# A change to a kernel

A Trainium2 kernel in Tile for eight cores. Each change is traced through the code before it is run; then its result is given, and at the end why.

## The inputs

From the reference program:

~~~python
D_MODEL = 1024
BATCH = 1
SEQ = 1024
DEPTH = 2
GRID_W = 64
CTX_LEN = 256
N_MIXERS = 2
EPS = 1e-6
RET_HEADS = 4
RET_DK = 256
RET_DV = 512
RET_QK = RET_HEADS * RET_DK
RET_V = RET_HEADS * RET_DV
RET_IN = 2 * RET_QK + 2 * RET_V
RET_CHUNK = 128
ROPE_BASE = 10000.0
LRU_WIDTH = 1280
LRU_BLOCKS = 10
LRU_BW = LRU_WIDTH // LRU_BLOCKS
CONV_W = 4
LRU_C = 8.0
N_RET = (DEPTH + 1) // 2
N_LRU = DEPTH // 2
kernel_name = "hybrid_retention_rglru_prefix_dit"
_drawn_inputs = setup_float32
def setup_float32(seed: int = 0) -> dict:
    key = jax.random.key(0)
    ks = jax.random.split(key, 24)
    f32 = jnp.float32
    nrm = lambda k, shape, s: jax.random.normal(k, shape, f32) * s
    x = nrm(ks[0], (BATCH, SEQ, D_MODEL), 1.0)
    c = nrm(ks[1], (BATCH, D_MODEL), 1.0)
    ctx = nrm(ks[2], (BATCH, CTX_LEN, D_MODEL), 1.0)
    c_ctx = nrm(ks[3], (D_MODEL,), 1.0)
    mod_w = nrm(ks[4], (DEPTH, D_MODEL, 3 * D_MODEL), D_MODEL ** -0.5)
    mod_b = nrm(ks[5], (DEPTH, 3 * D_MODEL), 0.02)
    norm_pre = 1.0 + nrm(ks[6], (DEPTH, D_MODEL), 0.02)
    norm_post = 1.0 + nrm(ks[7], (DEPTH, D_MODEL), 0.02)
    ret_w_in = nrm(ks[8], (N_RET, D_MODEL, RET_IN), D_MODEL ** -0.5)
    base = jnp.log1p(-(2.0 ** (-5.0 - jnp.arange(RET_HEADS, dtype=f32))))
    ret_log_decay = base * (1.0 + nrm(ks[9], (N_RET, 2, RET_HEADS), 0.1))
    ret_gn = 1.0 + nrm(ks[10], (N_RET, RET_V), 0.02)
    ret_w_out = nrm(ks[11], (N_RET, RET_V, D_MODEL), RET_V ** -0.5)
    lru_w_in = nrm(ks[12], (N_LRU, D_MODEL, 2 * LRU_WIDTH), D_MODEL ** -0.5)
    lru_conv_w = nrm(ks[13], (N_LRU, CONV_W, LRU_WIDTH), CONV_W ** -0.5)
    lru_conv_b = nrm(ks[14], (N_LRU, LRU_WIDTH), 0.01)
    lru_w_a = nrm(ks[15], (N_LRU, 2, LRU_BLOCKS, LRU_BW, LRU_BW), LRU_BW ** -0.5)
    lru_b_a = nrm(ks[16], (N_LRU, 2, LRU_WIDTH), 0.01)
    lru_w_x = nrm(ks[17], (N_LRU, 2, LRU_BLOCKS, LRU_BW, LRU_BW), LRU_BW ** -0.5)
    lru_b_x = nrm(ks[18], (N_LRU, 2, LRU_WIDTH), 0.01)
    a_pow_c = jax.random.uniform(ks[19], (N_LRU, 2, LRU_WIDTH), f32, 0.9, 0.999)
    a_base = a_pow_c ** (1.0 / LRU_C)
    lru_lambda = jnp.log(a_base) - jnp.log1p(-a_base)
    lru_w_out = nrm(ks[20], (N_LRU, LRU_WIDTH, D_MODEL), LRU_WIDTH ** -0.5)
    return {"x": x, "c": c, "ctx": ctx, "c_ctx": c_ctx,
            "mod_w": mod_w, "mod_b": mod_b, "norm_pre": norm_pre, "norm_post": norm_post,
            "ret_w_in": ret_w_in, "ret_log_decay": ret_log_decay, "ret_gn": ret_gn, "ret_w_out": ret_w_out,
            "lru_w_in": lru_w_in, "lru_conv_w": lru_conv_w, "lru_conv_b": lru_conv_b,
            "lru_w_a": lru_w_a, "lru_b_a": lru_b_a, "lru_w_x": lru_w_x, "lru_b_x": lru_b_x,
            "lru_lambda": lru_lambda, "lru_w_out": lru_w_out}
def setup_float32(seed=0):
    import zlib
    import numpy as np
    out = dict(_drawn_inputs(seed))
    spreads = {}
    factors = {'norm_pre': 2.705,
     'norm_post': 4.145,
     'ret_gn': 15.896,
     'lru_conv_b': 5.751,
     'lru_b_a': 64.0,
     'lru_b_x': 46.96}
    for name, (base, spread) in spreads.items():
        noise = np.random.default_rng([zlib.crc32(name.encode()), seed]).standard_normal(out[name].shape)
        drawn = base * np.exp(spread * noise) if base else spread * noise
        out[name] = __import__('jax').numpy.asarray(drawn.astype(out[name].dtype))
    for name, factor in factors.items():
        out[name] = (out[name] * factor).astype(out[name].dtype)
    return out
def setup_inputs():
    return {k: jnp.asarray(v).astype(jnp.bfloat16) for k, v in setup_float32(0).items()}
~~~

## The kernel

This version passes the check below. Parts that the changes do not touch are left out, as marked.

~~~python
import math
import numpy as np
import ml_dtypes
from concourse import mybir, bass
from concourse.libnrt import (TRN2_NUM_CORES_PER_NODE as NODE, PhysicalAddress,
                              get_dma_mask_from_physical, logical_to_physical_core_id)
from concourse.kernels.custom_comms.operand import DstId, remote_transfer
BF = mybir.dt.bfloat16
F32 = mybir.dt.float32
ALU = mybir.AluOpType
AF = mybir.ActivationFunctionType
C8 = ("core_a", "core_b", "hbm")
# ... lines 13 to 19 stand in the diff
    "ON": "dn", "aa2": "dn",
# ... lines 21 to 27 stand in the diff
}
def input_shard_spec():
    return {
        "x": (None, C8, None),
        "ctx": (None, C8, None),
        "mod_w": (None, None, C8),
        "mod_b": (None, C8),
    }
# ... lines 36 to 41 stand in the diff
    ang = np.concatenate([(tok // 64)[:, None] * inv, (tok % 64)[:, None] * inv], -1)
    t = np.zeros((8, 128, 1024 + 128 + 8), np.float64)
    p = np.arange(128)
    for c in range(8):
        qh, q4 = c % 2, c % 4
        a = ang.reshape(8, 2, 64, 128)[:, qh].reshape(512, 128).T
# ... lines 48 to 57 left out
def _perm_table():
    pe = np.zeros((128, 2, 2, 128), np.float32)
    for f in range(2):
        for r in range(8):
            for a_ in range(16):
                pe[32 * (r % 4) + 16 * f + a_, f, r // 4, 16 * r + a_] = 1.0
    return pe.astype(ml_dtypes.bfloat16)
def kernel(tc, ins, outs):
    nc = tc.nc
    V, S, T, P = nc.vector, nc.scalar, nc.tensor, nc.gpsimd
    out = outs[0]
    import contextlib
    es = contextlib.ExitStack()
    with es:
        sbp = es.enter_context(tc.tile_pool(name="sb", bufs=1))
        class SB:
            def tile(self, shape, dt, name):
                return sbp.tile(shape, dt, name=name, tag=SHARE.get(name, name))
# ... lines 76 to 93 stand in the diff
        S.dma_start(out=vec0[16:22, :], in_=ins["mod_b"][:, :].rearrange("l (u p) -> (l u) p", p=128))
        xl = sb.tile([128, 1024], BF, name="xl")
# ... lines 96 to 105 stand in the diff
        ldb = sb.tile([128, 2], F32, name="ldb")
        P.dma_start(out=ldb[:].unsqueeze(2),
                    in_=ins["ret_log_decay"][0][:, bass.ds(head, 1)].partition_broadcast(128))
        ident = sb.tile([128, 128], BF, name="ident")
        P.memset(ident[:], 0.0)
        P.affine_select(out=ident[:], in_=ident[:], compare_op=ALU.not_equal, fill=1.0, base=0,
# ... lines 112 to 117 stand in the diff
        V.memset(qtr[:], 0.25)
        S.activation(out=wk.tile([128, 1], F32, name="warm")[:], in_=epsb[:], func=AF.Tanh)
        win = ins["ret_w_in"][0].rearrange("(k p) n -> p k n", p=128)
        wlin = ins["lru_w_in"][0].rearrange("(k p) n -> p k n", p=128)
        wo0 = ins["ret_w_out"][0].rearrange("(k p) n -> p k n", p=128)
        wo1 = ins["lru_w_out"][0]
        def gate(v):
            tc.keep_in_program_order(P.memset(v, 0.0))
        def wchunk(srcs, name, gated=False):
            t = wp.tile([128, 4096], BF, name=name, tag="w")
# ... lines 128 to 130 left out
            for src in srcs:
                n = src.shape[1] * src.shape[2]
                nc.sync.dma_start(out=t[:, o:o + n].rearrange("p (a b) -> p a b", a=src.shape[1]), in_=src)
                o += n
            return t
        def bcast(pairs, pat, kind="rearrange", after=None):
            dsts = [d for d, _ in pairs]
            with tc.collective(replica_groups=G8, shared_outs=dsts, sems=1) as cc:
                (r,) = cc.sems
                inc = 0
                for d, s_ in pairs:
                    inc += cc.remote_dma_broadcast_einops(d, s_, remote_sem=r, **{kind: pat})
# ... lines 143 to 154 stand in the diff
        actb = sb.tile([128, 8, 2], BF, name="actb")
        V.tensor_scalar(out=actb[:].rearrange("p k v -> p v k"), in0=act0[:], scalar1=0.5, scalar2=None, op0=ALU.mult)
        def mods(l, mw):
            ps = psB([128, 3, 2])
            for u in range(3):
                for k in range(8):
                    T.matmul(out=ps[:, u, :], lhsT=mw[:, k, 128 * u:128 * u + 128], rhs=actb[:, k, :],
                             start=(k == 0), stop=(k == 7))
            m = sb.tile([128, 3, 2], F32, name=f"mod{l}")
            V.tensor_tensor(out=m[:], in0=ps[:], in1=v0[:, 16 + 3 * l:19 + 3 * l].unsqueeze(2).broadcast_to([128, 3, 2]),
                            op=ALU.add)
            M = sb.tile([128, 24, 2], F32, name=f"MOD{l}")
            return M, m
        def mods_send(l, M, m, after=None):
            bcast([(M[:].rearrange("p (r u) v -> p r (u v)", r=8), m[:].rearrange("p u v -> p (u v)"))],
                  "R p f -> S p R f", "repeat", after)
        def mods_fin(l, M):
            a = sb.tile([128, 8, 2], F32, name=f"A{l}")
            V.scalar_tensor_tensor(out=a[:], in0=M[:, 8:16, :], scalar=1.0,
                                   in1=vv[:, 8 * l:8 * l + 8].unsqueeze(2).broadcast_to([128, 8, 2]),
                                   op0=ALU.add, op1=ALU.mult)
            A.append(a)
        A = []
        W = {}
        def ld_v():
            W["kq"] = wchunk([win[:, :, bass.ds(1024 + head * 256, 256)], win[:, :, bass.ds(head * 256, 256)]], "wkq", True)
            W["v"] = wchunk([win[:, :, bass.ds(2048 + head * 512, 512)]], "wv", True)
        M0, m0 = mods(0, mw0)
        mods_send(0, M0, m0, ld_v)
        bst = wk.tile([32, 2, 6], F32, name="bst")
        bag = wk.tile([32, 2], F32, name="bag")
# ... lines 186 to 206 stand in the diff
        V.tensor_scalar(out=xnc[:], in0=xc[:], scalar1=rr[0:32, 1:2], scalar2=None, op0=ALU.mult)
        xT = sb.tile([128, 8, 2, 80], BF, name="xT")
        HS = sb.tile([128, 4, 2, 8, 64], BF, name="HS")
        HSX = sb.tile([128, 4, 2, 8, 16], BF, name="HSX")
        HL = sb.tile([128, 8, 8, 64], BF, name="HL")
        HX = sb.tile([128, 8, 8, 16], BF, name="HX")
        def ld_rest():
            mw1 = sb.tile([128, 8, 384], BF, name="modw1")
            gate(mw1[0:1, 0, 0:1])
            nc.sync.dma_start(out=mw1[:], in_=ins["mod_w"][1].rearrange("(k p) n -> p k n", p=128))
            W["m1"] = mw1
            W["g"] = wchunk([win[:, :, bass.ds(4096 + head * 512, 512)]], "wg", True)
            W["o"] = [wchunk([wo0[:, 4 * i:4 * i + 4, :]], f"wo{i}", True) for i in range(2)]
        def wl(i):
            W.setdefault("l", []).append(wchunk([wlin[:, :, 512 * i:512 * i + 512]], f"wl{i}", True))
        def ld_o():
# ... lines 223 to 229 stand in the diff
                T.transpose(out=ps[:, j, 0:128], in_=xn[:, 128 * k:128 * k + 128], identity=ident[:])
                T.transpose(out=ps[:, j, 128:160], in_=xnc[:, 128 * k:128 * k + 128], identity=ident[0:32, 0:32])
            for j in range(4):
                k = 4 * g + j
                V.tensor_scalar(out=HS[:, 0, :, k, :], in0=ps[:, j, 0:128].rearrange("p (q a) -> p q a", q=2),
                                scalar1=A[0][:, k, 0:1], scalar2=M0[:, k, 0:1], op0=ALU.mult, op1=ALU.add)
                S.activation(out=HSX[:, 0, :, k, :], in_=ps[:, j, 128:160].rearrange("p (q a) -> p q a", q=2),
                             func=AF.Identity, scale=A[0][:, k, 1:2], bias=M0[:, k, 1:2])
# ... lines 238 to 246 stand in the diff
        V.tensor_scalar(out=lg[:], in0=ldb[:], scalar1=-1.0, scalar2=None, op0=ALU.mult)
        V.tensor_tensor(out=lg[:], in0=lg[:], in1=ldb[:], op=ALU.min)
        nlg = sb.tile([128, 2], F32, name="nlg")
        V.tensor_scalar(out=nlg[:], in0=lg[:], scalar1=-1.0, scalar2=None, op0=ALU.mult)
        TM = sb.tile([128, 2, 1024], BF, name="TM")
        io = sb.tile([128, 1024], F32, name="io")
        P.iota(io[:, 0:896].rearrange("p (t r a) -> p t r a", t=4, r=14), pattern=[[16, 4], [128, 14], [1, 16]], base=-768,
               channel_multiplier=0, allow_small_or_imprecise_dtypes=True)
        P.iota(io[:, 896:1024].rearrange("p (r a) -> p r a", r=8), pattern=[[32, 8], [1, 16]], base=0,
               channel_multiplier=0, allow_small_or_imprecise_dtypes=True)
        dm = sb.tile([128, 1280], F32, name="dm")
        dp = sb.tile([128, 1280], F32, name="dp")
        dn = sb.tile([128, 1280], F32, name="dn")
        def mask_o(o):
            for (a_, b_, sc) in ((0, 896, offs[:, o:o + 1]), (896, 1024, offs[:, 2 + o:3 + o])):
                V.tensor_scalar(out=dp[:, a_:b_], in0=io[:, a_:b_], scalar1=sc, scalar2=0.0, op0=ALU.add, op1=ALU.max)
                V.tensor_scalar(out=dn[:, a_:b_], in0=io[:, a_:b_], scalar1=sc, scalar2=0.0, op0=ALU.add, op1=ALU.min)
                V.tensor_scalar(out=dm[:, a_:b_], in0=io[:, a_:b_], scalar1=sc, scalar2=0.0, op0=ALU.add, op1=ALU.is_equal)
            S.activation(out=dp[:, 0:1024], in_=dp[:, 0:1024], func=AF.Exp, scale=lg[:, 0:1])
            S.activation(out=dn[:, 0:1024], in_=dn[:, 0:1024], func=AF.Exp, scale=nlg[:, 1:2])
# ... lines 267 to 279 stand in the diff
        wgb = sb.tile([128, 2, 2, 32], BF, name="wgb")
        for j, nm in enumerate(["lru_w_a", "lru_w_x"]):
            w = ins[nm][0]
            P.dma_start(out=wga[:, j].unsqueeze(2), in_=w[:, bass.ds(pid, 1)].rearrange("d o i j -> i d o j"))
            P.dma_start(out=wgb[:, j].unsqueeze(2),
                        in_=w[:, bass.ds(blkB, 1), :, bass.ds(q4 * 32, 32)].rearrange("d o i j -> i d o j"))
        KVo = sb.tile([128, 3840], BF, name="KVo")
        KVp = sb.tile([128, 3840], BF, name="KVp")
# ... lines 288 to 290 left out
        cosb = tab[:, 0:512].unsqueeze(1).broadcast_to([128, 2, 512])
        sinb = tab[:, 512:1024].unsqueeze(1).broadcast_to([128, 2, 512])
        def qk(wofs, dst, scale):
# ... lines 294 to 300 left out
            for eo in range(2):
                for k in range(8):
                    T.matmul(out=pc[:, eo, :], lhsT=Wt[:, k, eo:256:2], rhs=HX[:, k].rearrange("p r a -> p (r a)"),
                             start=(k == 0), stop=(k == 7))
            raw = sb.tile([128, 2, 512], BF, name="raw")
            for eo in range(2):
                S.activation(out=raw[:, eo, :], in_=pl[eo][:], func=AF.Copy, scale=scale)
            S.activation(out=dst[:, :, 512:640], in_=pc[:], func=AF.Copy, scale=scale)
            t1 = sb.tile([128, 2, 512], BF, name="t1")
            t2 = sb.tile([128, 2, 512], BF, name="t2")
            V.tensor_tensor(out=t1[:], in0=raw[:], in1=cosb, op=ALU.mult)
            V.tensor_tensor(out=t2[:], in0=raw[:], in1=sinb, op=ALU.mult)
# ... lines 313 to 336 stand in the diff
        with tc.collective(replica_groups=G8, shared_outs=[KVp[:]], sems=2) as cc:
            passed = cc.remote_sem_update_broadcast(cc.sems[1]).ins
            for arm in tc.SwitchCoreId([mybir.EngineType.Pool], n=NODE if same else 4 * NODE):
                me = arm.pa.phys
                pd = peers[0 if same else (arm.node_id_4 & 1)][me]
                pa_ = PhysicalAddress.from_phys(pd)
                mask = get_dma_mask_from_physical(me, pd)
                n_eng = bin(mask).count("1")
                cc.remote_dma_fused([remote_transfer(dst_ids=[DstId(rid=pa_.rid, pnc=pa_.pnc)], dma_engine_mask=mask,
                                                     remote_sem=cc.sems[0].sem, src=KVo[:], dst=KVp[:])])
# ... lines 347 to 394 stand in the diff
        GR = sb.tile([128, 8, 4, 80], BF, name="GR")
        pgc = psA([128, 4, 128])
        def silu_gate(ps, n, gdst, sc=None):
            th = wk.tile([128, 512], BF, name="th")
            S.activation(out=th[:, 0:n], in_=ps, func=AF.Tanh, scale=0.5)
            if sc is None:
                V.scalar_tensor_tensor(out=gdst, in0=th[:, 0:n], scalar=1.0, in1=ps, op0=ALU.add, op1=ALU.mult)
            else:
                gq = wk.tile([128, 512], BF, name="gq")
                V.scalar_tensor_tensor(out=gq[:, 0:n], in0=th[:, 0:n], scalar=1.0, in1=ps, op0=ALU.add, op1=ALU.mult)
                V.tensor_scalar(out=gdst, in0=gq[:, 0:n].rearrange("p (r a) -> p r a", r=8), scalar1=sc, scalar2=None, op0=ALU.mult)
# ... lines 406 to 451 left out
        ON = sb.tile([128, 5, 512], BF, name="ON")
        OR = sb.tile([128, 5, 512], BF, name="OR")
# ... lines 454 to 456 left out
        def ret_out(pos, t):
            po = psA([128, 512])
            if t < 4:
                for J in range(10):
                    T.matmul(out=po[:], lhsT=SP[:, J, 128 * t:128 * t + 128], rhs=vview((KVo, KVp)[J // 5])[:, J % 5, :],
                             start=(J == 0), stop=(J == 9))
            else:
                for o in range(2):
                    T.matmul(out=po[:], lhsT=SC[:, o, :], rhs=vview((KVo, KVp)[o])[:, 4, :], start=(o == 0), stop=(o == 1))
            st6 = wk.tile([128, 6], F32, name="st6")
            mv = wk.tile([128, 2], F32, name="mv")
            V.bn_stats(out=st6[:], in_=po[:])
            V.bn_aggr(out=mv[:], in_=st6[:])
            rs = wk.tile([128, 1], F32, name="rs")
            S.activation(out=rs[:], in_=mv[:, 1:2], func=AF.Sqrt, bias=epsb[:])
            V.reciprocal(out=rs[:], in_=rs[:])
            nb = wk.tile([128, 1], F32, name="nb")
            V.tensor_scalar(out=nb[:], in0=mv[:, 0:1], scalar1=rs[:], scalar2=-1.0, op0=ALU.mult, op1=ALU.mult)
            S.activation(out=ON[:, pos, :], in_=po[:], func=AF.Identity, scale=rs[:], bias=nb[:])
        PIECES = ((0, 2, slice(0, 5, 4)), (2, 4, slice(1, 3, 1)), (4, 5, slice(3, 4, 1)))
        order = (0, 4, 1, 2, 3)
# ... lines 478 to 487 stand in the diff
            ps = psB([128, 4, n, 128], BF)
            for e in range(4):
                for pos in range(p0, p1):
                    T.transpose(out=ps[:, e, pos - p0, :], in_=OR[:, pos, 128 * e:128 * e + 128], identity=ident[:])
# ... lines 492 to 505 stand in the diff
            for j in range(4):
                k = 4 * g + j
                T.transpose(out=ps[:, j, 0:128], in_=xl[:, 128 * k:128 * k + 128], identity=ident[:])
                T.transpose(out=ps[:, j, 128:160], in_=xc[:, 128 * k:128 * k + 128], identity=ident[0:32, 0:32])
# ... lines 510 to 524 stand in the diff
        for mp in range(4):
            ps = psA([128, 2, 2, 80])
            for mm in range(2):
                m = 2 * mp + mm
                n = 0
                for e in range(4):
                    for h in range(4):
                        Wt = W["o"][h][:].rearrange("p (k n) -> p k n", k=4)
                        T.matmul(out=ps[:, mm], lhsT=Wt[:, e, 128 * m:128 * m + 128], rhs=gated[:, e, 2 * h:2 * h + 2, :],
# ... lines 534 to 536 left out
            V.tensor_tensor(out=yG[:, 2 * mp:2 * mp + 2, :], in0=ps[:].rearrange("p m q a -> p m (q a)"),
                            in1=GF[:, 2 * mp:2 * mp + 2].rearrange("p m q a -> p m (q a)"), op=ALU.mult)
        def ss_bcast(sq):
            ps = psB([128, 160])
            for m in range(8):
                T.matmul(out=ps[:], lhsT=ones[:], rhs=sq[:, m, :], start=(m == 0), stop=(m == 7))
            r1 = wk.tile([128, 160], F32, name="r1")
            S.activation(out=r1[:], in_=ps[:], func=AF.Sqrt, scale=1.0 / 1024, bias=epsb[:])
            r2 = wk.tile([128, 160], F32, name="r2")
            V.reciprocal(out=r2[:], in_=r1[:])
            r2b = wk.tile([128, 160], BF, name="r2b")
# ... lines 548 to 553 stand in the diff
            sl = slice(4 * kk, 4 * kk + 4)
            V.tensor_tensor(out=yG[:, sl], in0=yG[:, sl], in1=rb[:].unsqueeze(1).broadcast_to([128, 4, 160]), op=ALU.mult)
# ... lines 556 to 561 stand in the diff
        for k in range(8):
            if k % 4 == 0:
                V.tensor_tensor(out=xr1[:, k:k + 4], in0=x1[:, k:k + 4], in1=rb[:].unsqueeze(1).broadcast_to([128, 4, 160]), op=ALU.mult)
            V.tensor_scalar(out=h1[:, k, :, 0:64], in0=xr1v[:, k, :, 0:64], scalar1=A[1][:, k, 0:1],
                            scalar2=M1[:, k, 0:1], op0=ALU.mult, op1=ALU.add)
            S.activation(out=h1[:, k, :, 64:80], in_=xr1v[:, k, :, 64:80], func=AF.Identity, scale=A[1][:, k, 1:2],
                         bias=M1[:, k, 1:2])
# ... lines 569 to 613 left out
        def conv(b):
            xc_ = sb.tile([128, 1536], BF, name=f"xcv{b}")
            bias = sAB[:, b, 4:5]
            for c in (2, 0, 1):
                n = 512 if c < 2 else 256
                ps = psA([128, 512])
                src = xpl[b][:, 512 * c:512 * c + 515] if c < 2 else xpc[b][:, 0:259]
# ... lines 621 to 639 left out
        def gates(u):
# ... lines 641 to 643 left out
            for ax in range(2):
                dst = ta[u] if ax == 0 else tx[u]
                bias = hb[:, u, ax:ax + 1]
# ... lines 647 to 696 left out
        V.tensor_tensor_scan(out=hB[0:64], data0=aa[2][0:64], data1=w_[2][0:64], initial=0.0, op0=ALU.mult, op1=ALU.add)
        pc = psB([128, 1])
        T.matmul(out=pc[64:128, :], lhsT=ident[0:64, 0:64], rhs=hB[0:64, 639:640], start=True, stop=True,
                 tile_position=(0, 64))
# ... lines 701 to 703 left out
        V.tensor_copy(out=ini[64:128], in_=pc[64:128, :])
        V.tensor_tensor_scan(out=hB[64:128], data0=aa[2][64:128], data1=w_[2][64:128], initial=ini[64:128], op0=ALU.mult, op1=ALU.add)
        gates(1)
        decay(1)
        V.tensor_tensor_scan(out=hA[0][:], data0=aa[0][:], data1=w_[0][:], initial=0.0, op0=ALU.mult, op1=ALU.add)
# ... lines 709 to 712 left out
        ph = [psB([128, 512]) for _ in range(2)]
# ... lines 714 to 725 left out
        ps = psB([128, 2, 128])
# ... lines 727 to 729 left out
        S.copy(out=gsp[:], in_=ps[:])
        x1t = sb.tile([128, 1024], BF, name="x1t")
        ps = psB([128, 1024], BF)
# ... lines 733 to 736 left out
        S.copy(out=x1t[:], in_=ps[:])
        Gb = sb.tile([128, 8], BF, name="Gb")
        V.tensor_copy(out=Gb[:], in_=Gt[:, 1, :, 0])
        G1 = sb.tile([128, 1024], F32, name="G1")
        for g in range(2):
            ps = psB([128, 512])
            for j in range(4):
                k = 4 * g + j
                T.matmul(out=ps[:, 128 * j:128 * j + 128], lhsT=Gb[:, k:k + 1].broadcast_to([128, 128]), rhs=ident[:],
                         start=True, stop=True)
            S.copy(out=G1[:, 512 * g:512 * g + 512], in_=ps[:])
        fin(1)
        V.tensor_tensor_scan(out=hA[1][:, ::-1], data0=aa[1][:, ::-1], data1=w_[1][:, ::-1], initial=0.0,
                             op0=ALU.mult, op1=ALU.add)
        HA = sb.tile([128, 1024], BF, name="HA")
# ... lines 752 to 757 stand in the diff
        V.scalar_tensor_tensor(out=gd[:, 0:8, :].rearrange("p a b -> p (a b)"), in0=OA[:].rearrange("p a b -> p (a b)"),
                               scalar=0.5, in1=gs1[:, 0:8, :].rearrange("p a b -> p (a b)"), op0=ALU.mult, op1=ALU.mult)
        sq2 = sb.tile([128, 2], F32, name="sq2")
        ys = []
        for nh in range(2):
            ps = psA([128, 512])
            order = [8, 9] + list(range(8))
            for n, kt in enumerate(order):
                if kt < 8:
                    rhs = W1[kt // 4][:].rearrange("p (k n) -> p k n", k=4)[:, kt % 4, 512 * nh:512 * nh + 512]
                else:
                    rhs = W1[2][:, 1024 * (kt - 8) + 512 * nh:1024 * (kt - 8) + 512 * nh + 512]
                T.matmul(out=ps[:], lhsT=gd[:, kt, :], rhs=rhs, start=(n == 0), stop=(n == 9))
            S.activation(out=junk[:, 512 * nh:512 * nh + 512], in_=ps[:], func=AF.Square, accum_out=sq2[:, nh:nh + 1])
            ys.append(ps)
        r3 = sb.tile([128, 1], F32, name="r3")
        V.tensor_tensor(out=r3[:], in0=sq2[:, 0:1], in1=sq2[:, 1:2], op=ALU.add)
        S.activation(out=r3[:], in_=r3[:], func=AF.Sqrt, scale=1.0 / 1024, bias=epsb[:])
# ... lines 776 to 785 stand in the diff
~~~

## The check

Each version is built for the chip and then run in the instruction-level simulator with its race detector on. The run must end, and the outputs must be finite and agree with the reference within bounds. A version can fail by a data race, a semaphore race, a deadlock, NaN or inf, wrong values, a read of memory that it has not written, or a refusal by the build. The simulator fills memory that was never written with NaN and refuses most reads of bytes that still belong to an earlier tile. Tile gives a tile its slot at its first write; tiles of one tag take their slots in the order in which the code first writes them, while other ready work may be reordered; a deadlock over slots is found when the kernel is built.

## Change 1, to the kernel above

~~~diff
--- before.py
+++ after.py
@@ -13,7 +13,7 @@
 G8 = [list(range(8))]
 EPS = 1e-6
 SHARE = {
-    "io": "KVp", "ic": "KVp", "HSX": "CM", "w_0": "KVp", "raw": "mu0", "t1": "mu1", "t2": "w_1", "hA1": "x1",
+    "io": "KVp", "ic": "yG", "HSX": "CM", "w_0": "KVp", "raw": "mu0", "t1": "mu1", "t2": "w_1", "hA1": "x1",
     "HBs": "xn", "x1t": "xnc", "x2": "junk", "gd": "QT",
     "HS": "SP", "xcv0": "SP",
     "GS": "dm", "aa0": "dm",
@@ -21,7 +21,7 @@
     "OR": "dp", "aa1": "dp",
     "modw1": "modw0", "ta0": "modw0",
     "GR": "HL", "G1": "HL",
-    "GF": "KVo", "ta1": "KVo",
+    "GF": "modw0", "ta1": "KVo",
     "gated": "KVp", "x2f": "KVp",
     "tx0": "yG", "xr1": "yG", "tx1": "sqy", "sq1": "sqy", "ta2": "QT", "tx2": "CM", "xo": "HX", "hA0": "xT",
     "xcv1": "TM", "XA": "xn", "XB": "xnc", "HA": "xl", "OA": "xc",
@@ -36,6 +36,14 @@
 def _pair_peers(node4):
     ph = [logical_to_physical_core_id(g, node4, trn_type="TRN2") for g in range(NODE)]
     return {ph[g]: ph[g ^ 1] for g in range(NODE)}
+def _roots(node4):
+    ph = [logical_to_physical_core_id(g, node4, trn_type="TRN2") for g in range(NODE)]
+    d = {}
+    for g in range(NODE):
+        first = g - g % 8
+        total = sum(bin(get_dma_mask_from_physical(ph[q], ph[first])).count("1") for q in range(first, first + 8))
+        d[ph[g]] = (g % 8, ph[first], total)
+    return d
 def _core_tables():
     inv = (10000.0 ** (-np.arange(64, dtype=np.float64) / 64))
     tok = np.arange(1024)
@@ -76,18 +84,18 @@
         sb = SB()
         wk = es.enter_context(tc.tile_pool(name="wk", bufs=2))
         wp = es.enter_context(tc.tile_pool(name="wp", bufs=8))
-        pa = es.enter_context(tc.tile_pool(name="pa", bufs=5, space=bass.MemoryType.PSUM))
+        pa = es.enter_context(tc.tile_pool(name="pa", bufs=4, space=bass.MemoryType.PSUM))
         pb = es.enter_context(tc.tile_pool(name="pb", bufs=3, space=bass.MemoryType.PSUM))
         def psA(shape, dt=F32, name="psa"):
             return pa.tile(shape, dt, name=name, tag="a")
         def psB(shape, dt=F32, name="psb"):
             return pb.tile(shape, dt, name=name, tag="b")
+        pw = es.enter_context(tc.tile_pool(name="pw", bufs=1, space=bass.MemoryType.PSUM))
         pid = nc.partition_id()
         head = pid // 2
         ET = mybir.EngineType
         es.enter_context(tc.manual_schedule(engines={ET.PE, ET.Activation, ET.DVE, ET.SP}))
         mw0 = sb.tile([128, 8, 384], BF, name="modw0")
-        nc.sync.dma_start(out=mw0[:], in_=ins["mod_w"][0].rearrange("(k p) n -> p k n", p=128))
         vec0 = sb.tile([22, 128], BF, name="vec0")
         S.dma_start(out=vec0[0:8, :], in_=ins["c"][0].rearrange("(k p) -> k p", p=128))
         S.dma_start(out=vec0[8:16, :], in_=ins["c_ctx"][:].rearrange("(k p) -> k p", p=128))
@@ -96,10 +104,18 @@
         xc = sb.tile([32, 1024], BF, name="xc")
         nc.sync.dma_start(out=xl[:], in_=ins["x"][0])
         nc.sync.dma_start(out=xc[:], in_=ins["ctx"][0])
+        nc.sync.dma_start(out=mw0[:], in_=ins["mod_w"][0].rearrange("(k p) n -> p k n", p=128))
         vec = sb.tile([48, 128], BF, name="vec")
         S.dma_start(out=vec[0:16, :], in_=ins["norm_pre"][:, :].rearrange("l (k p) -> (l k) p", p=128))
         S.dma_start(out=vec[16:32, :], in_=ins["norm_post"][:, :].rearrange("l (k p) -> (l k) p", p=128))
         S.dma_start(out=vec[32:48, :], in_=ins["ret_gn"][0].rearrange("(k p) -> k p", p=128))
+        vecl = sb.tile([110, 128], BF, name="vecl")
+        S.dma_start(out=vecl[0:40, :], in_=ins["lru_conv_w"][0].rearrange("j (b p) -> (j b) p", p=128))
+        S.dma_start(out=vecl[40:50, :], in_=ins["lru_conv_b"][0].rearrange("(b p) -> b p", p=128))
+        for j, nm in enumerate(["lru_b_a", "lru_b_x", "lru_lambda"]):
+            S.dma_start(out=vecl[50 + 20 * j:70 + 20 * j, :], in_=ins[nm][0].rearrange("d (b p) -> (d b) p", p=128))
+        perm = sb.tile([128, 2, 2, 128], BF, name="perm")
+        S.dma_start(out=perm[:], in_=nc.inline_tensor(_perm_table(), name="perm_tab")[:])
         tab = sb.tile([128, 1160], BF, name="tab")
         rt = nc.inline_tensor(_core_tables(), name="core_tab")
         P.dma_start(out=tab[:].unsqueeze(1), in_=rt[bass.ds(pid, 1)].rearrange("o p c -> p o c"))
@@ -112,6 +128,12 @@
                         pattern=[[-1, 128]], channel_multiplier=1)
         ones = sb.tile([128, 128], BF, name="ones")
         V.memset(ones[:], 1.0)
+        zt = sb.tile([128, 512], BF, name="zt")
+        V.memset(zt[:], 0.0)
+        wps = pw.tile([128, 512], F32, name="wps")
+        def warm(n):
+            for _ in range(n):
+                T.matmul(out=wps[:], lhsT=ones[:], rhs=zt[:], start=True, stop=True)
         epsb = sb.tile([128, 1], F32, name="epsb")
         V.memset(epsb[:], EPS)
         qtr = sb.tile([128, 1], F32, name="qtr")
@@ -143,12 +165,16 @@
                 if after is not None:
                     after()
                 cc.wait_inc(r, inc, acquire=dsts)
+        ssq = sb.tile([128, 2], F32, name="ssq")
+        V.memset(ssq[:], 1.0)
         ps = psB([128, 22], BF)
         T.transpose(out=ps[:], in_=vec0[:], identity=ident[0:22, 0:22])
         v0 = sb.tile([128, 22], F32, name="v0")
         V.tensor_copy(out=v0[:], in_=ps[:])
         th0 = sb.tile([128, 16], F32, name="th0")
         S.activation(out=th0[:], in_=v0[:, 0:16], func=AF.Tanh, scale=0.5)
+        junk = sb.tile([128, 1024], BF, name="junk")
+        S.activation(out=junk[:], in_=xl[:], func=AF.Square, accum_out=ssq[:, 0:1])
         act0 = sb.tile([128, 2, 8], F32, name="act0")
         V.scalar_tensor_tensor(out=act0[:].rearrange("p v k -> p (v k)"), in0=th0[:], scalar=1.0, in1=v0[:, 0:16],
                                op0=ALU.add, op1=ALU.mult)
@@ -186,21 +212,17 @@
         for i in range(2):
             V.bn_stats(out=bst[:, i, :], in_=xc[:, 512 * i:512 * i + 512])
         V.bn_aggr(out=bag[:], in_=bst[:].rearrange("p a b -> p (a b)"))
-        ssq = sb.tile([128, 2], F32, name="ssq")
-        V.memset(ssq[:], 1.0)
         V.tensor_tensor(out=ssq[0:32, 1:2], in0=bag[:, 0:1], in1=bag[:, 0:1], op=ALU.mult)
         V.tensor_tensor(out=ssq[0:32, 1:2], in0=ssq[0:32, 1:2], in1=bag[:, 1:2], op=ALU.add)
         rr = sb.tile([128, 2], F32, name="rr")
+        S.activation(out=rr[:, 0:1], in_=ssq[:, 0:1], func=AF.Sqrt, scale=1.0 / 1024, bias=epsb[:])
+        V.reciprocal(out=rr[:, 0:1], in_=rr[:, 0:1])
         S.activation(out=rr[0:32, 1:2], in_=ssq[0:32, 1:2], func=AF.Sqrt, bias=epsb[0:32])
-        junk = sb.tile([128, 1024], BF, name="junk")
-        S.activation(out=junk[:], in_=xl[:], func=AF.Square, accum_out=ssq[:, 0:1])
-        S.activation(out=rr[:, 0:1], in_=ssq[:, 0:1], func=AF.Sqrt, scale=1.0 / 1024, bias=epsb[:])
         ps = psB([128, 48], BF)
         T.transpose(out=ps[:], in_=vec[:], identity=ident[0:48, 0:48])
         vv = sb.tile([128, 48], F32, name="vv")
         V.tensor_copy(out=vv[:], in_=ps[:])
         V.reciprocal(out=rr[0:32, 1:2], in_=rr[0:32, 1:2])
-        V.reciprocal(out=rr[:, 0:1], in_=rr[:, 0:1])
         xn = sb.tile([128, 1024], BF, name="xn")
         xnc = sb.tile([32, 1024], BF, name="xnc")
         V.tensor_scalar(out=xn[:], in0=xl[:], scalar1=rr[:, 0:1], scalar2=None, op0=ALU.mult)
@@ -223,7 +245,7 @@
             W["o"] += [wchunk([wo0[:, 4 * i:4 * i + 4, :]], f"wo{i}", True) for i in range(2, 4)]
             wl(0)
         mods_fin(0, M0)
-        for g in range(2):
+        def make_h(g):
             ps = psB([128, 4, 160], BF)
             for j in range(4):
                 k = 4 * g + j
@@ -238,9 +260,19 @@
             for h in range(1, 4):
                 V.tensor_copy(out=HS[:, h, :, 4 * g:4 * g + 4, :], in_=HS[:, 0, :, 4 * g:4 * g + 4, :])
                 P.tensor_copy(out=HSX[:, h, :, 4 * g:4 * g + 4, :], in_=HSX[:, 0, :, 4 * g:4 * g + 4, :])
-            srcs = [t[:].rearrange("p h q k a -> p (h q) k a")[:, :, 4 * g:4 * g + 4, :] for t in (HS, HSX)]
-            bcast([(HL[:, 4 * g:4 * g + 4], srcs[0]), (HX[:, 4 * g:4 * g + 4], srcs[1])],
-                  "R p S k a -> S p k R a", "rearrange", ld_rest if g == 1 else None)
+        make_h(0)
+        make_h(1)
+        warm(11)
+        with tc.collective(replica_groups=G8, shared_outs=[HL[:], HX[:]], sems=2) as cc:
+            inc = []
+            for g in range(2):
+                srcs = [t[:].rearrange("p h q k a -> p (h q) k a")[:, :, 4 * g:4 * g + 4, :] for t in (HS, HSX)]
+                inc.append(sum(cc.remote_dma_broadcast_einops(d[:, 4 * g:4 * g + 4], s_, remote_sem=cc.sems[g],
+                                                              rearrange="R p S k a -> S p k R a")
+                               for d, s_ in zip((HL, HX), srcs)))
+            ld_rest()
+            for g in range(2):
+                cc.wait_inc(cc.sems[g], inc[g], acquire=[HL[:, 4 * g:4 * g + 4], HX[:, 4 * g:4 * g + 4]])
         offs = sb.tile([128, 6], F32, name="offs")
         V.tensor_copy(out=offs[:], in_=tab[:, 1152:1158])
         lg = sb.tile([128, 2], F32, name="lg")
@@ -267,13 +299,7 @@
             V.tensor_tensor(out=dp[:, 0:1024], in0=dp[:, 0:1024], in1=dn[:, 0:1024], op=ALU.add)
             V.scalar_tensor_tensor(out=TM[:, o, :], in0=dp[:, 0:1024], scalar=-1.0, in1=dm[:, 0:1024], op0=ALU.add, op1=ALU.add)
         mask_o(0)
-        vecl = sb.tile([110, 128], BF, name="vecl")
-        S.dma_start(out=vecl[0:40, :], in_=ins["lru_conv_w"][0].rearrange("j (b p) -> (j b) p", p=128))
-        S.dma_start(out=vecl[40:50, :], in_=ins["lru_conv_b"][0].rearrange("(b p) -> b p", p=128))
-        for j, nm in enumerate(["lru_b_a", "lru_b_x", "lru_lambda"]):
-            S.dma_start(out=vecl[50 + 20 * j:70 + 20 * j, :], in_=ins[nm][0].rearrange("d (b p) -> (d b) p", p=128))
-        perm = sb.tile([128, 2, 2, 128], BF, name="perm")
-        S.dma_start(out=perm[:], in_=nc.inline_tensor(_perm_table(), name="perm_tab")[:])
+        mask_o(1)
         blkB = pid // 4 + 8
         q4 = pid % 4
         wga = sb.tile([128, 2, 2, 128], BF, name="wga")
@@ -313,24 +339,58 @@
             V.tensor_tensor(out=dst[:, 0, 0:512], in0=t1[:, 0, :], in1=t2[:, 1, :], op=ALU.subtract)
             V.tensor_tensor(out=dst[:, 1, 0:512], in0=t2[:, 0, :], in1=t1[:, 1, :], op=ALU.add)
         qk(0, kview(KVo), 1.0)
-        mask_o(1)
-        CM = sb.tile([128, 2, 512], BF, name="CM")
-        ic = sb.tile([128, 512], F32, name="ic")
-        P.iota(ic[:].rearrange("p (t r a) -> p t r a", t=4, r=8), pattern=[[16, 4], [128, 8], [1, 16]], base=256,
-               channel_multiplier=0, allow_small_or_imprecise_dtypes=True)
-        for o in range(2):
-            V.tensor_scalar(out=dp[:, 512 * o:512 * o + 512], in0=ic[:], scalar1=offs[:, 4 + o:5 + o], scalar2=None, op0=ALU.add)
-        V.tensor_scalar(out=dn[:, 0:1024], in0=dp[:, 0:1024], scalar1=-1.0, scalar2=1280.0, op0=ALU.mult, op1=ALU.add)
-        S.activation(out=dp[:, 0:1024], in_=dp[:, 0:1024], func=AF.Exp, scale=lg[:, 0:1])
-        S.activation(out=dn[:, 0:1024], in_=dn[:, 0:1024], func=AF.Exp, scale=lg[:, 1:2])
-        V.tensor_tensor(out=CM[:].rearrange("p t f -> p (t f)"), in0=dp[:, 0:1024], in1=dn[:, 0:1024], op=ALU.add)
+        L = {}
+        def lru_consts():
+            ps = psB([128, 110], BF)
+            T.transpose(out=ps[:], in_=vecl[:], identity=ident[0:110, 0:110])
+            vl = sb.tile([128, 11, 10], F32, name="vl")
+            V.tensor_copy(out=vl[:].rearrange("p r b -> p (r b)"), in_=ps[:])
+            sAB = sb.tile([128, 2, 11], F32, name="sAB")
+            V.tensor_copy(out=sAB[:, 0, :].unsqueeze(2), in_=vl[:, :, bass.ds(pid, 1)])
+            V.tensor_copy(out=sAB[:, 1, :].unsqueeze(2), in_=vl[:, :, bass.ds(blkB, 1)])
+            sBb = sb.tile([128, 6], BF, name="sBb")
+            V.tensor_copy(out=sBb[:], in_=sAB[:, 1, 5:11])
+            sel4 = tab[:, 1024:1152]
+            ps = psB([128, 6])
+            T.matmul(out=ps[:], lhsT=sel4, rhs=sBb[:], start=True, stop=True)
+            cst = sb.tile([128, 3, 3], F32, name="cst")
+            for d in range(2):
+                V.tensor_copy(out=cst[:, d, :], in_=sAB[:, 0, 5 + d:11:2])
+            for r4 in range(4):
+                V.tensor_copy(out=cst[32 * r4:32 * r4 + 32, 2, :], in_=ps[32 * r4:32 * r4 + 32, r4 % 2:6:2])
+            hb = sb.tile([128, 3, 2], F32, name="hb")
+            V.tensor_scalar(out=hb[:], in0=cst[:, :, 0:2], scalar1=0.5, scalar2=None, op0=ALU.mult)
+            lam = sb.tile([128, 3], F32, name="lam")
+            V.tensor_copy(out=lam[:], in_=cst[:, :, 2])
+            spa = sb.tile([128, 3], F32, name="spa")
+            spm = sb.tile([128, 3], F32, name="spm")
+            V.tensor_scalar(out=spm[:], in0=lam[:], scalar1=-1.0, scalar2=0.0, op0=ALU.mult, op1=ALU.max)
+            V.tensor_scalar(out=spa[:], in0=lam[:], scalar1=-1.0, scalar2=None, op0=ALU.mult)
+            V.tensor_tensor(out=spa[:], in0=spa[:], in1=lam[:], op=ALU.min)
+            S.activation(out=spa[:], in_=spa[:], func=AF.Exp)
+            S.activation(out=spa[:], in_=spa[:], func=AF.Ln, bias=1.0)
+            V.tensor_tensor(out=spa[:], in0=spa[:], in1=spm[:], op=ALU.add)
+            hcn = sb.tile([128, 3], F32, name="hcn")
+            V.tensor_scalar(out=hcn[:], in0=spa[:], scalar1=-4.0, scalar2=None, op0=ALU.mult)
+            dg = sb.tile([128, 2, 4, 128], BF, name="dg")
+            for b in range(2):
+                for j in range(4):
+                    V.tensor_scalar(out=dg[:, b, j, :], in0=ident[:], scalar1=sAB[:, b, j:j + 1], scalar2=None, op0=ALU.mult)
+            xpl = [sb.tile([128, 1028], BF, name=f"xpl{i}") for i in range(2)]
+            xpc = [sb.tile([128, 260], BF, name=f"xpc{i}") for i in range(2)]
+            for t, n in ((xpl[0], 1026), (xpl[1], 1026), (xpc[0], 258), (xpc[1], 258)):
+                V.memset(t[:, 0:2], 0.0)
+                V.memset(t[:, n:n + 2], 0.0)
+            L.update(sAB=sAB, sel4=sel4, hb=hb, hcn=hcn, dg=dg, xpl=xpl, xpc=xpc)
         for i in range(5):
             ps = psA([128, 512])
             for k in range(8):
                 lh = HL[:, k, 2 * i:2 * i + 2, :].rearrange("p r a -> p (r a)") if i < 4 else HX[:, k].rearrange("p r a -> p (r a)")
                 T.matmul(out=ps[:], lhsT=lh, rhs=W["v"][:, 512 * k:512 * k + 512], start=(k == 0), stop=(k == 7))
             S.copy(out=vview(KVo)[:, i, :], in_=ps[:])
-            if i == 2:
+            if i == 1:
+                lru_consts()
+            if i == 3:
                 M1, m1 = mods(1, W["m1"])
         peers = [_pair_peers(0), _pair_peers(1)]
         same = peers[0] == peers[1]
@@ -347,48 +407,27 @@
             cc.wait_inc(cc.sems[0], n_eng, acquire=[KVp[:]])
             cc.wait_inc(cc.sems[1], passed.remote_sem_inc(), acquire=[KVp[:]])
         mods_send(1, M1, m1, ld_o)
-        ps = psB([128, 110], BF)
-        T.transpose(out=ps[:], in_=vecl[:], identity=ident[0:110, 0:110])
-        vl = sb.tile([128, 11, 10], F32, name="vl")
-        V.tensor_copy(out=vl[:].rearrange("p r b -> p (r b)"), in_=ps[:])
-        sAB = sb.tile([128, 2, 11], F32, name="sAB")
-        V.tensor_copy(out=sAB[:, 0, :].unsqueeze(2), in_=vl[:, :, bass.ds(pid, 1)])
-        V.tensor_copy(out=sAB[:, 1, :].unsqueeze(2), in_=vl[:, :, bass.ds(blkB, 1)])
-        sBb = sb.tile([128, 6], BF, name="sBb")
-        V.tensor_copy(out=sBb[:], in_=sAB[:, 1, 5:11])
-        sel4 = tab[:, 1024:1152]
-        ps = psB([128, 6])
-        T.matmul(out=ps[:], lhsT=sel4, rhs=sBb[:], start=True, stop=True)
-        cst = sb.tile([128, 3, 3], F32, name="cst")
-        for d in range(2):
-            V.tensor_copy(out=cst[:, d, :], in_=sAB[:, 0, 5 + d:11:2])
-        for r4 in range(4):
-            V.tensor_copy(out=cst[32 * r4:32 * r4 + 32, 2, :], in_=ps[32 * r4:32 * r4 + 32, r4 % 2:6:2])
-        hb = sb.tile([128, 3, 2], F32, name="hb")
-        V.tensor_scalar(out=hb[:], in0=cst[:, :, 0:2], scalar1=0.5, scalar2=None, op0=ALU.mult)
-        lam = sb.tile([128, 3], F32, name="lam")
-        V.tensor_copy(out=lam[:], in_=cst[:, :, 2])
-        spa = sb.tile([128, 3], F32, name="spa")
-        spm = sb.tile([128, 3], F32, name="spm")
-        V.tensor_scalar(out=spm[:], in0=lam[:], scalar1=-1.0, scalar2=0.0, op0=ALU.mult, op1=ALU.max)
-        V.tensor_scalar(out=spa[:], in0=lam[:], scalar1=-1.0, scalar2=None, op0=ALU.mult)
-        V.tensor_tensor(out=spa[:], in0=spa[:], in1=lam[:], op=ALU.min)
-        S.activation(out=spa[:], in_=spa[:], func=AF.Exp)
-        S.activation(out=spa[:], in_=spa[:], func=AF.Ln, bias=1.0)
-        V.tensor_tensor(out=spa[:], in0=spa[:], in1=spm[:], op=ALU.add)
-        hcn = sb.tile([128, 3], F32, name="hcn")
-        V.tensor_scalar(out=hcn[:], in0=spa[:], scalar1=-4.0, scalar2=None, op0=ALU.mult)
-        dg = sb.tile([128, 2, 4, 128], BF, name="dg")
-        for b in range(2):
-            for j in range(4):
-                V.tensor_scalar(out=dg[:, b, j, :], in0=ident[:], scalar1=sAB[:, b, j:j + 1], scalar2=None, op0=ALU.mult)
-        xpl = [sb.tile([128, 1028], BF, name=f"xpl{i}") for i in range(2)]
-        xpc = [sb.tile([128, 260], BF, name=f"xpc{i}") for i in range(2)]
-        for t, n in ((xpl[0], 1026), (xpl[1], 1026), (xpc[0], 258), (xpc[1], 258)):
-            V.memset(t[:, 0:2], 0.0)
-            V.memset(t[:, n:n + 2], 0.0)
+        sAB, sel4, hb, hcn, dg, xpl, xpc = L["sAB"], L["sel4"], L["hb"], L["hcn"], L["dg"], L["xpl"], L["xpc"]
         mods_fin(1, M1)
         qk(2048, QT[:], 1.0 / 16)
+        CM = sb.tile([128, 2, 512], BF, name="CM")
+        ic = sb.tile([128, 512], F32, name="ic")
+        P.iota(ic[:].rearrange("p (t r a) -> p t r a", t=4, r=8), pattern=[[16, 4], [128, 8], [1, 16]], base=256,
+               channel_multiplier=0, allow_small_or_imprecise_dtypes=True)
+        for o in range(2):
+            V.tensor_scalar(out=dp[:, 512 * o:512 * o + 512], in0=ic[:], scalar1=offs[:, 4 + o:5 + o], scalar2=None, op0=ALU.add)
+        V.tensor_scalar(out=dn[:, 0:1024], in0=dp[:, 0:1024], scalar1=-1.0, scalar2=1280.0, op0=ALU.mult, op1=ALU.add)
+        S.activation(out=dp[:, 0:1024], in_=dp[:, 0:1024], func=AF.Exp, scale=lg[:, 0:1])
+        S.activation(out=dn[:, 0:1024], in_=dn[:, 0:1024], func=AF.Exp, scale=lg[:, 1:2])
+        V.tensor_tensor(out=CM[:].rearrange("p t f -> p (t f)"), in0=dp[:, 0:1024], in1=dn[:, 0:1024], op=ALU.add)
+        Gt = sb.tile([128, 2, 8, 2], F32, name="Gt")
+        for l, M in enumerate((M0, M1)):
+            V.tensor_tensor(out=Gt[:, l], in0=M[:, 16:24, :],
+                            in1=vv[:, 16 + 8 * l:24 + 8 * l].unsqueeze(2).broadcast_to([128, 8, 2]), op=ALU.mult)
+        GF = sb.tile([128, 8, 2, 80], F32, name="GF")
+        for q in range(2):
+            S.copy(out=GF[:, :, q, 0:64], in_=Gt[:, 0, :, 0:1].broadcast_to([128, 8, 64]))
+            S.copy(out=GF[:, :, q, 64:80], in_=Gt[:, 0, :, 1:2].broadcast_to([128, 8, 16]))
         hgn = sb.tile([128, 4], F32, name="hgn")
         V.tensor_scalar(out=hgn[:], in0=vv[:, bass.ds(32 + 4 * head, 4)], scalar1=0.5, scalar2=None, op0=ALU.mult)
         GS = sb.tile([128, 8, 4, 80], BF, name="GS")
@@ -478,10 +517,6 @@
         def ld_l2():
             wl(3)
             wl(4)
-        def send(i):
-            p0, p1, _ = PIECES[i]
-            bcast([(OR[:, p0:p1].rearrange("p t f -> p (t f)"), ON[:, p0:p1].rearrange("p t f -> p (t f)"))],
-                  "R (S a) f -> S (R a) f", "rearrange", ld_l2 if i == 2 else None)
         def combine(i):
             p0, p1, tsl = PIECES[i]
             n = p1 - p0
@@ -492,14 +527,16 @@
             for e in range(4):
                 V.tensor_tensor(out=gav[:, e, :, tsl, :], in0=ps[:, e].rearrange("p t (r a) -> p r t a", r=8),
                                 in1=GRv[:, :, e, tsl, :], op=ALU.mult)
-        ret_out(0, 0)
-        ret_out(1, 4)
-        send(0)
-        ret_out(2, 1)
-        ret_out(3, 2)
-        send(1)
-        ret_out(4, 3)
-        send(2)
+        with tc.collective(replica_groups=G8, shared_outs=[OR[:]], sems=3) as cc:
+            for i, (p0, p1, _) in enumerate(PIECES):
+                for pos in range(p0, p1):
+                    ret_out(pos, order[pos])
+                inc = cc.remote_dma_broadcast_einops(
+                    OR[:, p0:p1].rearrange("p t f -> p (t f)"), ON[:, p0:p1].rearrange("p t f -> p (t f)"),
+                    remote_sem=cc.sems[i], rearrange="R (S a) f -> S (R a) f")
+                if i == 2:
+                    ld_l2()
+                cc.wait_inc(cc.sems[i], inc, acquire=[OR[:, p0:p1]])
         combine(0)
         for g in range(2):
             ps = psB([128, 4, 160], BF)
@@ -510,15 +547,8 @@
             for q in range(2):
                 V.tensor_copy(out=xT[:, 4 * g:4 * g + 4, q, 0:64], in_=ps[:, :, 64 * q:64 * q + 64])
                 V.tensor_copy(out=xT[:, 4 * g:4 * g + 4, q, 64:80], in_=ps[:, :, 128 + 16 * q:144 + 16 * q])
-        Gt = sb.tile([128, 2, 8, 2], F32, name="Gt")
-        for l, M in enumerate((M0, M1)):
-            V.tensor_tensor(out=Gt[:, l], in0=M[:, 16:24, :],
-                            in1=vv[:, 16 + 8 * l:24 + 8 * l].unsqueeze(2).broadcast_to([128, 8, 2]), op=ALU.mult)
-        GF = sb.tile([128, 8, 2, 80], F32, name="GF")
-        for q in range(2):
-            P.tensor_copy(out=GF[:, :, q, 0:64], in_=Gt[:, 0, :, 0:1].broadcast_to([128, 8, 64]))
-            P.tensor_copy(out=GF[:, :, q, 64:80], in_=Gt[:, 0, :, 1:2].broadcast_to([128, 8, 16]))
         combine(1)
+        warm(5)
         combine(2)
         yG = sb.tile([128, 8, 160], BF, name="yG")
         sqy = sb.tile([128, 8, 160], BF, name="sqy")
@@ -548,6 +578,7 @@
             V.tensor_copy(out=r2b[:], in_=r2[:])
             return r2b
         rb = ss_bcast(sqy)
+        warm(9)
         x1 = sb.tile([128, 8, 160], BF, name="x1")
         sq1 = sb.tile([128, 8, 160], BF, name="sq1")
         for kk in range(2):
@@ -556,6 +587,7 @@
             V.tensor_tensor(out=x1[:, sl], in0=yG[:, sl], in1=xT[:, sl].rearrange("p k q a -> p k (q a)"), op=ALU.add)
             S.activation(out=sq1[:, sl], in_=x1[:, sl], func=AF.Square)
         rb = ss_bcast(sq1)
+        warm(8)
         xr1 = sb.tile([128, 8, 160], BF, name="xr1")
         h1 = sb.tile([128, 8, 2, 80], BF, name="h1")
         xr1v = xr1[:].rearrange("p k (q a) -> p k q a", q=2)
@@ -752,6 +784,10 @@
         V.tensor_tensor(out=HA[:], in0=hA[0][:, 256:1280], in1=hA[1][:, 0:1024], op=ALU.add)
         OA = sb.tile([128, 8, 128], BF, name="OA")
         bcast([(OA[:], HA[:].rearrange("p (s t) -> p s t", s=8))], A2A)
+        OUT = [wp.tile([128, 8, 512], BF, name=f"OUT{i}", tag="w") for i in range(2)]
+        for i in range(2):
+            P.memset(OUT[i][:], 0.0)
+        warm(10)
         gd = sb.tile([128, 10, 128], BF, name="gd")
         for f in range(2):
             V.scalar_tensor_tensor(out=gd[:, 8 + f, :], in0=OB[f][:], scalar=0.5, in1=gsp[:, f, :], op0=ALU.mult, op1=ALU.mult)
@@ -776,10 +812,26 @@
         V.reciprocal(out=r3[:], in_=r3[:])
         x2 = sb.tile([128, 1024], BF, name="x2")
         x2f = sb.tile([128, 1024], F32, name="x2f")
-        OUT = [wp.tile([128, 8, 512], BF, name=f"OUT{i}", tag="w") for i in range(2)]
         for nh in range(2):
             sl = slice(512 * nh, 512 * nh + 512)
             V.scalar_tensor_tensor(out=x2f[:, sl], in0=ys[nh][:], scalar=r3[:], in1=G1[:, sl], op0=ALU.mult, op1=ALU.mult)
             V.tensor_tensor(out=x2[:, sl], in0=x2f[:, sl], in1=x1t[:, sl], op=ALU.add)
-            bcast([(OUT[nh][:], x2[:, sl])], "R p f -> S p R f", "repeat")
-            nc.sync.dma_start(out=out[0].rearrange("(r p) d -> p r d", p=128)[:, :, sl], in_=OUT[nh][:])
+        roots = [_roots(0), _roots(1)]
+        same = roots[0] == roots[1]
+        with tc.collective(replica_groups=G8, shared_outs=[OUT[0][:], OUT[1][:]], sems=3) as cc:
+            passed = cc.remote_sem_update_broadcast(cc.sems[2]).ins
+            for arm in tc.SwitchCoreId([mybir.EngineType.Pool], n=NODE if same else 4 * NODE):
+                me = arm.pa.phys
+                rank, pd, total = roots[0 if same else (arm.node_id_4 & 1)][me]
+                pa_ = PhysicalAddress.from_phys(pd)
+                mask = get_dma_mask_from_physical(me, pd)
+                for nh in range(2):
+                    cc.remote_dma_fused([remote_transfer(dst_ids=[DstId(rid=pa_.rid, pnc=pa_.pnc)], dma_engine_mask=mask,
+                                                         remote_sem=cc.sems[nh].sem, src=x2[:, 512 * nh:512 * nh + 512],
+                                                         dst=OUT[nh][:, rank, :])])
+                if rank == 0:
+                    for nh in range(2):
+                        cc.wait_inc(cc.sems[nh], total, acquire=[OUT[nh][:]])
+            cc.wait_inc(cc.sems[2], passed.remote_sem_inc(), acquire=[x2[:]])
+        for nh in range(2):
+            nc.sync.dma_start(out=out[0].rearrange("(r p) d -> p r d", p=128)[:, :, 512 * nh:512 * nh + 512], in_=OUT[nh][:])
~~~

### Trace

1. The diff, in order.
- `SHARE`: `ic` moves from tag `KVp` to `yG`, `GF` from `KVo` to `modw0`.
- `_roots`: a table from physical core to (rank, root, total).
- Pools: `pa` goes from 5 to 4 bufs; `pw` is new with 1 buf.
- DMAs: `mw0` is issued after `xl` and `xc`; `vecl` and `perm` load early.
- `zt`, `wps`, `warm`: dummy matmuls.
- `ssq`, `junk`, `rr`: Square and Sqrt come earlier.
- `make_h(0)`, `make_h(1)`, then one collective on `HL`/`HX` with two semaphores.
- `mask_o(1)` earlier; `lru_consts()` inside the V loop; `mods(1)` at `i == 3`.
- `CM`, `Gt`, `GF` after `qk(2048)`; `GF` written by S instead of P.
- The three `send` calls become one collective with `sems=3`.
- `OUT` is taken early and zeroed on P; the last broadcast becomes a gather to rank 0.

2. PSUM space. `pa` 4 + `pb` 3 + `pw` 1 = 8 banks, and the Trainium skill's PSUM page gives 8. `wps` is 512 fp32 = 2 KiB, one bank. Do four `pa` slots suffice? The widest printed holding is `pgc` plus a rotating tile, or `ys` with two tiles. The psA users in the hidden body of `qk` are left out. Nothing printed needs five at once.

3. Tag `modw0`. First writes are `mw0`, `mw1` (in `ld_rest`), `GF`, then `ta0`. The last reader of `mw1` is `mods(1, W["m1"])`, at `i == 3` of the V loop. `GF` comes later, after `qk(2048)`. `GF` is 8·2·80·4 = 5120 bytes and `mw0` is 8·384·2 = 6144, so it fits. Could `GF` wait on itself? It is written on S after work on PE that needs no `GF`. `GF` is read by the `yG` multiply, and `gates`, which writes `ta0`, follows `h1`. Closed.

4. Tag `yG`. `ic` is 2048 bytes against 2560 for `yG`. The order is `ic`, `yG`, then `xr1` and `tx0`. `ic` is read by two V instructions for `CM`, long before `yG`. Tag `KVp` now runs `io`, `KVp`, then later tiles; both `mask_o` calls, the only printed readers of `io`, precede `KVp`. Would `ic` left under `KVp` have clashed after the move? Yes, and the retag removes that.

5. `dp`, `dn`, `dm`. V runs `mask_o(0)`, `mask_o(1)`, then the `CM` lines. `OR` (tag `dp`), `ON` (tag `dn`) and `GS` (tag `dm`) follow all of these in the code. `CM` shares with `HSX`, whose last readers are the two `HX` sends, earlier. Closed.

6. Early statistics. `V.memset(ssq[:], 1.0)` stands before the Square that writes `ssq[:, 0:1]` through `accum_out`. Sqrt into `rr[:, 0:1]` reads it after that, and the reciprocal follows on V. Column 1 of rows 0 to 31 comes from `bag`; its reciprocal remains after the `vv` copy. Both columns are ready before `xn` and `xnc`.

7. `warm`. `ones` and `zt` are memset before the first call. Contraction is 128, output [128, 512], both operands bf16. `start=True` clears bits in the bank of `wps` only, and no other tile lives there. Repeated writes come from one engine, and the PSUM page has matmul writes landing in issue order. No reader exists. `zt` adds 1 KiB per partition, small growth.

8. The `HL`/`HX` collective. For g = 0 two sends increment `sems[0]` and `inc[0]` is their sum; for g = 1 the same on `sems[1]`. Each wait takes the whole sum of its own semaphore, so no other increment can meet it. `zip((HL, HX), srcs)` pairs them as before, with slices `4*g:4*g+4`. `ld_rest` stands before both waits: does its gate on `mw1` depend on them? It needs `mods(0)` done, which is earlier. `wg`, `wo0`, `wo1` are the third to fifth of eight `w` slots.

9. `lru_consts` at `i == 1`. `vecl`, `tab`, `pid` and `blkB` are ready. PE transposes, V copies to `vl`, `sAB`, `sBb`, then PE multiplies by `sel4`. V does not wait there on any later PE work, so the in-order queues do not cross. The seven names in `L` are restored after `mods_send`. The remaining names are local, and no printed line uses them outside.

10. The `OR` collective. With `order` = (0, 4, 1, 2, 3), pieces run positions 0–1, 2–3 and 4, matching the removed calls. Each piece has its own semaphore, waited with its own `inc`. Does a wait block later `ret_out` calls? Those run on PE, V and S and do not read `OR`; they write other slices of `ON`. `ld_l2` is before the last wait. By count, `wl4` is the twelfth `w` chunk if `wl1` and `wl2` precede it; kq, v and g free three slots, which would leave `wl4` wanting `wo0`. The calls for `wl1` and `wl2` are left out, and the old `send(2)` called `ld_l2` at the same place before its wait. The moved code adds no edge, so the count alone shows no new cycle.

11. `OUT`. Each is 8·512·2 = 8192 bytes, one `w` slot. The live chunks then are the three of `W1`; the `wl` readers come before. Three plus two is within eight. P writes SBUF, which is legal. On rank 1 to 7 the final DMA reads these zeroed bytes, so no unwritten read occurs.

12. Final gather, by rank. Rank 0 sends to itself, rank 7 to `ph[first]`; each writes `OUT[nh][:, rank, :]`, [128, 512] from `x2[:, 512*nh:...]`. The eight slices are disjoint. `total` sums the bit counts of the same masks that the senders use, self included. Can root's memset land after a peer's write? `OUT` is in `shared_outs` and memset is an earlier access to it, the same hand-over as `KVp`. Root waits on `sems[0]` and `sems[1]` for `total`, acquiring `OUT`, before SP reads. Other ranks receive no increment on those two and do not wait. `sems[2]` is incremented by all and waited by all. No hang on these lines.

13. Is `wait_inc` inside an arm cumulative over the arms traced at build time? The printed lines do not show it. Only one arm executes per core. The mask from a core to itself is also not shown, but sender and `total` use the same function.

14. Values. Rank 0 writes the full result: rank r at rows 128r to 128r+127, as the old `R` did. The other seven write zeros to their own output. If every core's copy is compared, that is wrong values; the check as printed does not say which copy is read. The memset and `if rank == 0` form a consistent design for one gathered output.

15. Weighing. No race or cycle follows from the printed lines. First remaining risk is the output of ranks 1 to 7 (wrong values), then the wait inside the arms (hang). The riskiest new access is SP's read of `OUT` on rank 0, closed by `cc.wait_inc(cc.sems[nh], total, acquire=[OUT[nh][:]])`. Forecast: a pass, with moderate confidence.

Verdict before the run: it passes the check (chance of passing: 68 in 100).

### Result

The version passed the check.

## Why change 1 passed

A near version deadlocked:

~~~text
concourse.bass_interp.DeadlockException: Deadlock detected!
Tile ic_735 (needed by I-736, InstIota from kernel.py::415) is waiting for a slot of tag 'KVp' of pool 'sb' (bufs=1); all of that tag's slots are held by KVp_362.
Tile GR_754 (needed by I-902, InstRemoteDMABroadcastHostgenTriggerAnt from kernel.py::160) is waiting for a slot of tag 'HL' of pool 'sb' (bufs=1); all of that tag's slots are held by HL_240.
Tile psb_793 (needed by I-794, InstMatmult from kernel.py::462) is waiting for a slot of tag 'b' of pool 'pb' (bufs=3); all of that tag's slots are held by psb_758, psb_785, psb_789.
[cut]
~~~

From that version to this one:

~~~diff
--- before.py
+++ after.py
@@ -14,5 +14,5 @@
 EPS = 1e-6
 SHARE = {
-    "io": "KVp", "ic": "KVp", "HSX": "CM", "w_0": "KVp", "raw": "mu0", "t1": "mu1", "t2": "w_1", "hA1": "x1",
+    "io": "KVp", "ic": "yG", "HSX": "CM", "w_0": "KVp", "raw": "mu0", "t1": "mu1", "t2": "w_1", "hA1": "x1",
     "HBs": "xn", "x1t": "xnc", "x2": "junk", "gd": "QT",
     "HS": "SP", "xcv0": "SP",
~~~

The place most likely to break was the `CM` block, which this change moves behind `qk(2048, QT[:], 1.0 / 16)` and so behind the pair exchange that first writes `KVp`. Before the change, `ic` was written between `io` and `KVp` and was finished with before `KVp` needed the slot. After the move, only `"ic": "yG"` keeps it safe. The rule is stated under "The check": a tile takes its slot at its first write, and tiles of one tag do so in code order. Tag `yG` now runs `ic`, `yG`, `xr1`, `tx0`. The readers of `ic` are the two V adds into `dp`, which come well before `yG`.

The near version differs only in `"ic": "KVp"`. Its message says `ic_735` waits for tag `KVp`, held by `KVp_362`. `KVp` is read by `ret_out`, through `vview((KVo, KVp)[J // 5])`. V is under `manual_schedule`, so the `bn_stats` of `ret_out` stand behind the adds that need `ic`. `ret_out` is called five times and `pa` has four slots, so the matmuls of its last call, which read `KVp`, wait for one of those `bn_stats`. The cycle is therefore `ic` → release of `KVp` → `ret_out` → V work behind `ic`. The link from `CM` to the scores is in left-out lines. The `GR` and `psb` waits are likely consequences. The build finds this deadlock, so no program reaches a chip.

The trace in hindsight. Step 4 decided it: the order on `yG`, and the clash that `ic` under `KVp` would have made.

Step 12 is false in "Other ranks receive no increment on those two and do not wait". The closing DMA stands after the join, so on every core it waits for the largest announced count, and the join pads the arms that announced none.

Step 13's doubt is closed by the same rule, and step 14's about the zeros on ranks 1 to 7 by the pass. Step 12's "the same hand-over as KVp" was a guess about the builder. Steps 2 and 10 partly rest on left-out psA users and `wl` calls. The counts in steps 4, 7 and 10 (2048 and 2560 bytes, 1 KiB, twelfth chunk) hold.

To carry over. When a block is moved past the first write of another tile in a one-slot tag, list that tag's first writes in the new order and check that the older tile's last readers neither stand behind the moved block on an engine kept in program order nor wait, through data or slots, for work that does.
